# A change to a kernel

A Trainium2 kernel in raw Bass for eight cores. Each change is traced through the code before it is run; then its result is given, and at the end why.

## The inputs

From the reference program:

~~~python
D_MODEL = 1024
BATCH = 1
SEQ = 512
DEPTH = 2
CHUNK = 64
N_MIXERS = 2
N_A_LAYERS = (DEPTH + 1) // 2
N_B_LAYERS = DEPTH // 2
EPS = 1e-6
NEG_INF = -1e30
GMLP_CHUNK = 128
GMLP_FFN = 6 * D_MODEL
GMLP_HALF = GMLP_FFN // 2
GMLP_GROUPS = 8
GMLP_GROUP_WIDTH = GMLP_HALF // GMLP_GROUPS
HEAD_DIM = 64
N_Q_HEADS = D_MODEL // HEAD_DIM
N_KV_HEADS = 4
Q_PER_KV = N_Q_HEADS // N_KV_HEADS
Q_WIDTH = N_Q_HEADS * HEAD_DIM
KV_WIDTH = N_KV_HEADS * HEAD_DIM
WINDOW = 128
WINDOW_CHUNKS = WINDOW // CHUNK
ROPE_THETA = 10000.0
PEER_HEADS = 8
PEER_KEYS = 128
PEER_EXPERTS = PEER_KEYS * PEER_KEYS
PEER_QUERY_DIM = 256
PEER_HALF = PEER_QUERY_DIM // 2
PEER_TOPK = 16
PEER_TOKEN_BLOCK = 128
kernel_name = "hybrid_gmlp_swa_sink_peer_stream"
_drawn_inputs = setup_inputs
def setup_inputs(seed: int = 0) -> dict:
    key = jax.random.key(seed)
    ks = jax.random.split(key, 24)
    f32 = jnp.float32
    nrm = lambda k, shape, scale: jax.random.normal(k, shape, f32) * scale
    return {
        "x": nrm(ks[0], (BATCH, SEQ, D_MODEL), 1.0),
        "mix_norm_g": 1.0 + nrm(ks[1], (DEPTH, D_MODEL), 0.01),
        "ffn_norm_g": 1.0 + nrm(ks[2], (DEPTH, D_MODEL), 0.01),
        "gmlp_w_in": nrm(ks[3], (N_A_LAYERS, D_MODEL, GMLP_FFN), D_MODEL ** -0.5),
        "gmlp_b_in": nrm(ks[4], (N_A_LAYERS, GMLP_FFN), 0.01),
        "gmlp_ln_g": 1.0 + nrm(ks[5], (N_A_LAYERS, GMLP_HALF), 0.01),
        "gmlp_ln_b": nrm(ks[6], (N_A_LAYERS, GMLP_HALF), 0.01),
        "gmlp_w_s": nrm(ks[7], (N_A_LAYERS, GMLP_GROUPS, GMLP_CHUNK, GMLP_CHUNK), 0.5 * GMLP_CHUNK ** -0.5),
        "gmlp_b_s": 1.0 + nrm(ks[8], (N_A_LAYERS, GMLP_GROUPS, GMLP_CHUNK), 0.1),
        "gmlp_w_out": nrm(ks[9], (N_A_LAYERS, GMLP_HALF, D_MODEL), GMLP_HALF ** -0.5),
        "gmlp_b_out": nrm(ks[10], (N_A_LAYERS, D_MODEL), 0.01),
        "attn_w_qkv": nrm(ks[11], (N_B_LAYERS, D_MODEL, Q_WIDTH + 2 * KV_WIDTH), D_MODEL ** -0.5),
        "attn_b_qkv": nrm(ks[12], (N_B_LAYERS, Q_WIDTH + 2 * KV_WIDTH), 0.01),
        "attn_q_gain": 1.0 + nrm(ks[13], (N_B_LAYERS, HEAD_DIM), 0.01),
        "attn_k_gain": 1.0 + nrm(ks[14], (N_B_LAYERS, HEAD_DIM), 0.01),
        "attn_sinks": nrm(ks[15], (N_B_LAYERS, N_Q_HEADS), 0.5),
        "attn_w_o": nrm(ks[16], (N_B_LAYERS, Q_WIDTH, D_MODEL), Q_WIDTH ** -0.5),
        "attn_b_o": nrm(ks[17], (N_B_LAYERS, D_MODEL), 0.01),
        "peer_w_query": nrm(ks[18], (DEPTH, D_MODEL, PEER_HEADS * PEER_QUERY_DIM), D_MODEL ** -0.5),
        "peer_keys_1": nrm(ks[19], (DEPTH, PEER_KEYS, PEER_HALF), PEER_HALF ** -0.5),
        "peer_keys_2": nrm(ks[20], (DEPTH, PEER_KEYS, PEER_HALF), PEER_HALF ** -0.5),
        "peer_expert_u": nrm(ks[21], (DEPTH, PEER_EXPERTS, D_MODEL), D_MODEL ** -0.5),
        "peer_expert_v": nrm(ks[22], (DEPTH, PEER_EXPERTS, D_MODEL), PEER_HEADS ** -0.5),
    }
def setup_inputs(seed=0):
    import zlib
    import numpy as np
    out = dict(_drawn_inputs(seed))
    spreads = {}
    factors = {'gmlp_ln_g': 4.025,
     'gmlp_ln_b': 4.073,
     'attn_b_qkv': 3.53,
     'attn_q_gain': 8.0,
     'attn_k_gain': 8.0,
     'attn_sinks': 8.0,
     'attn_b_o': 3.815}
    for name, (base, spread) in spreads.items():
        noise = np.random.default_rng([zlib.crc32(name.encode()), seed]).standard_normal(out[name].shape)
        drawn = base * np.exp(spread * noise) if base else spread * noise
        out[name] = __import__('jax').numpy.asarray(drawn.astype(out[name].dtype))
    for name, factor in factors.items():
        out[name] = (out[name] * factor).astype(out[name].dtype)
    return out
~~~

## The kernel

This version passes the check below. Parts that the changes do not touch are left out, as marked.

~~~python
from contextlib import ExitStack
import concourse.bass as bass
import numpy as np
from concourse import mybir
ALU = mybir.AluOpType
ACT = mybir.ActivationFunctionType
F32 = mybir.dt.float32
BF16 = mybir.dt.bfloat16
U32 = mybir.dt.uint32
AX_X = mybir.AxisListType.X
P = 128
CORES = 8
SEQ = 512
D = 1024
KT = D // P
OWN = SEQ // CORES
HALF = 3072
GROUPS = 8
FT = HALF // P
FT_GROUP = FT // GROUPS
HD = 64
SLOTS = 8
QK_HEADS = SLOTS + 4
PH = 8
TOPK = 16
NKEYS = 128
EXPERTS = NKEYS * NKEYS
EPS = 1e-6
NEG = -1e30
LOWEST = -3.0e38
CH = 4096
NV = NU = NOUT = HALF // 512
C_V, C_U, C_OUT = 0, NV, NV + NU
NSPLIT = NV + NU + NOUT
ROWSUM_AFTER = 4
D_Q0, D_KV, D_Q, D_WO, D_Q1 = 0, 4, 5, 7, 9
NDIRECT = 13
CHUNKS = NSPLIT + NDIRECT
RAW = 4
WSP = 3
U_RING, V_RING, DIAGS = 8, 6, 8
ARENA = 18504
ROUNDS = [PH, PH // 2]
PIECE = TOPK // 2
WEIGHED = TOPK // 4
AHEAD = 2
COL_GAIN, COL_UB, COL_LNG, COL_LNB, NCOLS = 0, 32, 56, 80, 104
def build(nc, x_main, x_prev, stream, columns, rows, v_bias, mix_main, mix_prev, b_s, peer_gain, keys,
          u_table0, v_table0, u_table1, v_table1, qkv_bias, qk_gain, rope, key_mask, sinks, out):
    u_tables, v_tables = [u_table0, u_table1], [v_table0, v_table1]
    with ExitStack() as ctx:
        def sb(name, shape, dt=F32):
            return ctx.enter_context(nc.sbuf_tensor(name, shape, dt))
        sems = {}
        def sem(name):
            if name not in sems:
                sems[name] = ctx.enter_context(nc.semaphore(name))
            return sems[name]
        xres = sb("xres", [P, D])
        raw = [sb(f"raw{b}", [P, CH]) for b in range(RAW)]
        wsp = [sb(f"wsp{b}", [P, CH]) for b in range(WSP)]
        cols = sb("cols", [P, NCOLS])
        bias_row = sb("bias_row", [1, D])
        gain_b = sb("gain_b", [P, D])
        spread_row = gain_b[0:1, :]
        ident = sb("ident", [P, P])
        twin = sb("twin", [P, P])
        ones = sb("ones", [P, P])
        iota16 = sb("iota16", [P, TOPK])
        epsilon = sb("epsilon", [P, 1])
        keysT = sb("keysT", [P, 2, 2, NKEYS])
        small = sb("small", [P, 64])
        junk = sb("junk", [P, D])
        arena = sb("arena", [P, ARENA])
        acc = ctx.enter_context(nc.psum_tensor("acc", [P, D], F32))
        mid = ctx.enter_context(nc.psum_tensor("mid", [P, D], F32))
        pb = {i: ctx.enter_context(nc.psum_tensor(f"bank{i}", [P, 512], F32)) for i in range(4, 8)}
        accs = [acc[:, 0:512], acc[:, 512:1024]]
        mids = [mid[:, 0:512], mid[:, 512:1024]]
        class Area:
            def __init__(self):
                self.at = 0
            def take(self, words, dt=F32):
                a = arena[:, self.at:self.at + words]
                self.at += words
                assert self.at <= ARENA, self.at
                return a if dt == F32 else a.bitcast(dt)
        a = Area()
        vm = a.take(HALF)
        ve = a.take(NV * 256).rearrange("p (c n) -> p c n", c=NV)
        u_T = a.take(HALF).rearrange("p (f t) -> p f t", f=FT)
        vbias = a.take(HALF)
        mix_add = vbias.rearrange("p (f t) -> p f t", f=FT)
        wm = a.take(1024).rearrange("p (g i) -> p g i", g=GROUPS)
        wp = a.take(1024).rearrange("p (g i) -> p g i", g=GROUPS)
        rowsum = a.take(1024).rearrange("p (g i) -> p g i", g=GROUPS)
        bs_b = a.take(1024).rearrange("p (g i) -> p g i", g=GROUPS)
        hT = [a.take(512, BF16).rearrange("p (k t) -> p k t", k=KT) for _ in range(2)]
        heT = [a.take(256, BF16).rearrange("p (k t) -> p k t", k=KT) for _ in range(2)]
        yf = [a.take(512) for _ in range(2)]
        y_T = [[a.take(256, BF16).rearrange("p (f t) -> p f t", f=4) for _ in range(2)] for _ in range(2)]
        bn_m = a.take(36).rearrange("p (c s) -> p c s", c=NV)
        bn_e = a.take(36).rearrange("p (c s) -> p c s", c=NV)
        xe = vm[0:OWN, 0:D]
        xn, xen = u_T.rearrange("p f t -> p (f t)")[:, 0:D], u_T.rearrange("p f t -> p (f t)")[0:OWN, D:2 * D]
        hTf = u_T.rearrange("p f t -> p (f t)")[:, 2 * D:3 * D].rearrange("p (k t) -> p k t", k=KT)
        heTf = vm[:, D:D + 512].rearrange("p (k t) -> p k t", k=KT)
        a = Area()
        u_rows = [a.take(D) for _ in range(U_RING)]
        v_rows = [a.take(D) for _ in range(V_RING)]
        diag = [a.take(P) for _ in range(DIAGS)]
        xT = a.take(D)
        q_T = a.take(2 * 256).rearrange("p (b n) -> p b n", b=2)
        q_rows = [a.take(256) for _ in range(2)]
        expert = a.take(P, U32).rearrange("p (r k) -> p r k", r=PH)
        dots = a.take(P).rearrange("p (r k) -> p r k", r=PH)
        gates = a.take(P).rearrange("p (r k) -> p r k", r=PH)
        best = a.take(P).rearrange("p (r k) -> p r k", r=PH)
        spare = junk[:, 0:256].rearrange("p (s n) -> p s n", s=2)
        cand = junk[:, 256:512]
        spare_c = junk[:, 512:768]
        routing = sb("routing", [P, 232])
        topv = routing[:, 0:32].rearrange("p (s k) -> p s k", s=2)
        topi = routing[:, 32:64].bitcast(U32).rearrange("p (s k) -> p s k", s=2)
        topf = routing[:, 64:96].rearrange("p (s k) -> p s k", s=2)
        bestp = routing[:, 96:112].bitcast(U32)
        place = routing[:, 112:128].bitcast(U32).rearrange("p (s k) -> p s k", s=2)
        placef = routing[:, 144:160]
        chosen = routing[:, 176:192].rearrange("p (s k) -> p s k", s=2)
        hot = junk[:, 768:1024].rearrange("p (k j) -> p k j", j=TOPK)
        nbest = routing[:, 208:216]
        gsum = routing[:, 216:224]
        grec = routing[:, 224:232]
        a = Area()
        bqkv = a.take(1024)
        rope_c = a.take(QK_HEADS * HD).rearrange("p (h d) -> p h d", d=HD)
        rope_s = a.take(QK_HEADS * HD).rearrange("p (h d) -> p h d", d=HD)
        mask = a.take(512)
        sink = a.take(SLOTS)
        qkg = a.take(2 * HD).rearrange("p (s d) -> p s d", s=2)
        rope_t = a.take(2 * HD).rearrange("p (s d) -> p s d", s=4)
        assert a.at <= U_RING * D
        qkv = a.take(1024)
        turned = a.take(QK_HEADS * HD)
        t_c = a.take(QK_HEADS * HD)
        t_s = a.take(QK_HEADS * HD)
        squares = a.take(QK_HEADS * HD)
        qk_T = a.take(768).rearrange("p (b t) -> p b t", b=6)
        prob = a.take(1024).rearrange("p (r b k) -> p r b k", r=2, b=4)
        prob_T = a.take(1024).rearrange("p (r b t) -> p r b t", r=2, b=4)
        attn_T = a.take(512).rearrange("p (z b t) -> p z b t", z=2, b=4)
        x1c = a.take(512)
        head_ss, head_rt, head_rs = a.take(12), a.take(12), a.take(12)
        smax, nmax, ssum, esink, srec = (a.take(8) for _ in range(5))
        assert a.at <= (U_RING + V_RING) * D
        x2c = xres[:, 0:512]
        ss, root, rstd = small[:, 0:8], small[:, 8:16], small[:, 16:24]
        mv_m, mv_e = small[:, 24:26], small[:, 26:28]
        mean_e, dev_e, sd, rs = small[:, 28:29], small[:, 29:30], small[:, 30:32], small[:, 32:34]
        raw_loaded = [sem(f"raw_loaded{b}") for b in range(RAW)]
        wide_loaded = [sem(f"wide_loaded{b}") for b in range(WSP)]
        hi_done, lo_done = sem("hi_done"), sem("lo_done")
        split_used = sem("split_used")
        class Chain:
            def __init__(self, eng, name):
                self.eng, self.sem, self.n = eng, sem(name), 0
            def link(self, ins):
                ins.then_inc(self.sem, 1)
                self.n += 1
                self.eng.wait_ge(self.sem, self.n)
        def direct_place(i):
            b = i % (RAW + WSP)
            if b < RAW:
                r = (NSPLIT + b) % RAW
                before = (NSPLIT + b - r) // RAW
                return raw[r], raw_loaded[r], before + i // (RAW + WSP)
            return wsp[b - RAW], wide_loaded[b - RAW], i // (RAW + WSP)
        def direct(i, inner):
            return direct_place(i)[0][:, :].rearrange("p (k n) -> p k n", n=inner)
        def parts(c):
            w = wsp[c % WSP]
            return [w[:, 0:CH // 2].bitcast(BF16), w[:, CH // 2:CH].bitcast(BF16)]
        def mix_bank(c, f):
            bank = pb[4 + c % 2] if f // 2 else mids[c % 2]
            return bank[:, P * (f % 2):P * (f % 2) + P]
        block = ctx.enter_context(nc.Block())
        @block.sync
# ... lines 188 to 244 left out
        def _(pool):
            pool.dma_start(cols[:, :], columns).then_inc(sem("cols_loaded"), 16)
            nc.gpsimd.memset(ident[:, :], 0.0).then_inc(sem("pool_chain"), 1)
            nc.gpsimd.memset(twin[:, :], 0.0).then_inc(sem("pool_chain"), 1)
            nc.gpsimd.memset(ones[:, :], 1.0).then_inc(sem("ones_ready"), 1)
            pool.wait_ge(sem("pool_chain"), 2)
            nc.gpsimd.affine_select(out=ident[:, :], in_=ident[:, :], pattern=[[-1, P]], compare_op=ALU.not_equal,
                                    fill=1.0, base=0, channel_multiplier=1).then_inc(sem("ident_ready"), 1)
            for n, base in enumerate((0, OWN, -OWN)):
# ... lines 254 to 256 left out
            nc.gpsimd.iota(iota16[:, :], [[1, TOPK]], base=0, channel_multiplier=0,
                           allow_small_or_imprecise_dtypes=True).then_inc(sem("iota_ready"), 1)
            pool.wait_ge(raw_loaded[2], 16)
            pool.dma_start(wm, mix_main).then_inc(sem("mix_loaded"), 16)
            pool.dma_start(wp, mix_prev).then_inc(sem("mix_loaded"), 16)
            pool.dma_start(bias_row[:, :], rows[0:1, :]).then_inc(sem("rows_loaded"), 16)
            pool.dma_start(keysT[:, :, :, :], keys).then_inc(sem("keys_loaded"), 16)
            pool.wait_ge(sem("row_spread"), 2)
            pool.dma_start(spread_row[:, :], peer_gain[0:1, :]).then_inc(sem("gain_loaded0"), 16)
# ... lines 266 to 285 left out
            def rotation_tables():
                pool.wait_ge(sem("rope_loaded"), 32)
                for w, heads in enumerate((slice(0, SLOTS), slice(SLOTS, QK_HEADS))):
                    n = heads.stop - heads.start
                    for side in range(2):
                        at = slice(HD // 2 * side, HD // 2 * (side + 1))
                        g = qkg[:, w, at].unsqueeze(1).broadcast_to([P, n, HD // 2])
                        for t, table in enumerate((rope_c, rope_s)):
                            angle = rope_t[:, 2 * w + t, :].unsqueeze(1).broadcast_to([P, n, HD // 2])
                            nc.gpsimd.tensor_tensor(table[:, heads, at], g, angle, ALU.mult).then_inc(sem("rope_ready"), 1)
            def gathers(layer):
                n, rounds = f"{layer}", ROUNDS[layer]
                def gather_u(r, k):
                    g = r * TOPK + k
                    if k % PIECE == 0:
                        pool.wait_ge(sem("expert_ready" + n), g // PIECE + 1)
                    if g >= U_RING:
                        pool.wait_ge(sem("dot_done" + n), g - U_RING + 1)
                    pool.indirect_dma_start(u_rows[g % U_RING], None, u_tables[layer],
                                            bass.IndirectOffsetOnAxis(ap=expert[:, r, k:k + 1], axis=0)) \
                        .then_inc(sem(f"u_loaded{g % U_RING}"), 16)
                def gather_v(r, k):
                    g = r * TOPK + k
                    if g >= V_RING:
                        pool.wait_ge(sem("row_added" + n), g - V_RING + 1)
                    pool.indirect_dma_start(v_rows[g % V_RING], None, v_tables[layer],
                                            bass.IndirectOffsetOnAxis(ap=expert[:, r, k:k + 1], axis=0)) \
                        .then_inc(sem(f"v_loaded{g % V_RING}"), 16)
# ... lines 314 to 327 left out
        def _(act):
            chain = Chain(act, "act_chain")
            link = chain.link
            def split_hi(c, halves=(0, 1)):
                if c >= WSP:
                    act.wait_ge(split_used, c - WSP + 1)
                for h in halves:
                    if c == 0 and h == 0:
                        act.wait_ge(sem("first_half_loaded"), 16)
                    else:
                        act.wait_ge(raw_loaded[c % RAW], 16 * (c // RAW + 1))
                    at = slice(CH // 2 * h, CH // 2 * h + CH // 2)
                    nc.scalar.copy(parts(c)[0][:, at], raw[c % RAW][:, at]).then_inc(hi_done, 1)
            def first_norm():
# ... lines 342 to 357 left out
                for half in range(2):
                    act.wait_ge(sem("row_spread"), half + 1)
                    nc.scalar.copy(bs_b[:, 4 * half:4 * half + 4, :].rearrange("p g i -> p (g i)"), accs[half]) \
                        .then_inc(sem("bs_ready"), 1)
            def gmlp():
                for c in range(NV):
                    split_hi(c + WSP)
                    if c == ROWSUM_AFTER + 1:
                        act.wait_ge(sem("rowsum_mm"), 1)
                        for half in range(2):
                            nc.scalar.copy(rowsum[:, 4 * half:4 * half + 4, :].rearrange("p g i -> p (g i)"), accs[half]) \
                                .then_inc(sem("rowsum_ready"), 1)
                    act.wait_ge(sem("v_biased"), 3 * c + 1)
# ... lines 371 to 374 left out
                def y_hi(c):
                    act.wait_ge(sem("y_ready"), c + 1)
                    if c >= 2:
                        act.wait_ge(split_used, C_OUT + c - 1)
                    nc.scalar.copy(y_T[c % 2][0].rearrange("p f t -> p (f t)"), yf[c % 2]).then_inc(sem("y_hi"), 1)
# ... lines 380 to 427 left out
            def queries(layer):
                for r in range(AHEAD):
                    query(layer, r)
            def expert_weights(layer):
                n, rounds = f"{layer}", ROUNDS[layer]
                def gate_exp(r):
                    act.wait_ge(sem("best_ready" + n), r + 1)
                    nc.scalar.activation(gates[:, r, :], best[:, r, :], ACT.Exp, bias=nbest[:, r:r + 1],
                                         scale=rstd[:, 2 + 2 * layer:3 + 2 * layer], accum_out=gsum[:, r:r + 1]).then_inc(sem("gate_exp" + n), 1)
                gate_exp(0)
                for i in range(TOPK // WEIGHED * rounds):
                    r, k0 = WEIGHED * i // TOPK, WEIGHED * i % TOPK
                    at = slice(k0, k0 + WEIGHED)
                    if k0 == 0 and r + AHEAD < rounds:
                        query(layer, r + AHEAD)
                    act.wait_ge(sem("dot_done" + n), WEIGHED * (i + 1))
                    nc.scalar.activation(dots[:, r, at], dots[:, r, at], ACT.Gelu_apprx_tanh).then_inc(sem("dot_gelu" + n), 1)
                    if k0 == PIECE and r + 1 < rounds:
                        gate_exp(r + 1)
                    act.wait_ge(sem("weight_ready" + n), i + 1)
                    for k in range(k0, k0 + WEIGHED):
# ... lines 449 to 451 left out
                        m = P if layer == 0 else OWN
                        same = ident if layer == 0 else twin
                        nc.scalar.activation(diag[g % DIAGS][:, 0:m], same[:, 0:m], ACT.Copy,
                                             scale=dots[:, r, k:k + 1]).then_inc(sem("diag_ready" + n), 1)
            def attention():
                act.wait_ge(sem("x1_ready"), 2)
                nc.scalar.activation(junk[:, :], xres[:, :], ACT.Square, accum_out=ss[:, 3:4]).then_inc(sem("attn_ss"), 1)
                act.wait_ge(sem("attn_ss"), 1)
                nc.scalar.activation(root[:, 3:4], ss[:, 3:4], ACT.Sqrt, scale=1.0 / D, bias=epsilon[:, 0:1])
                act.wait_ge(sem("attn_twin"), 1)
                nc.scalar.activation(root[:, 5:6], mids[0][:, 0:1], ACT.Sqrt, scale=1.0 / D,
                                     bias=epsilon[:, 0:1]).then_inc(sem("attn_root"), 1)
                for n in range(3):
                    at = slice(4 * n, 4 * n + 4)
                    act.wait_ge(sem("qkv_ready"), n + 1)
                    w = slice(HD * at.start, HD * at.stop)
                    nc.scalar.activation(squares[:, w], qkv[:, w], ACT.Square).then_inc(sem("heads_squared"), 1)
                    act.wait_ge(sem("head_ss"), n + 1)
                    nc.scalar.activation(head_rt[:, at], head_ss[:, at], ACT.Sqrt, scale=1.0 / HD,
                                         bias=epsilon[:, 0:1]).then_inc(sem("head_root"), 1)
                act.wait_ge(sem("q_tr"), 1)
                nc.scalar.copy(qk_T[:, 0:4, :].rearrange("p b t -> p (b t)"), pb[4][:, :]).then_inc(sem("q_T"), 1)
                act.wait_ge(sem("k_tr"), 1)
                nc.scalar.copy(qk_T[:, 4:6, :].rearrange("p b t -> p (b t)"), pb[5][:, 0:256]).then_inc(sem("k_T"), 1)
                for r in range(2):
                    act.wait_ge(sem("max_ready"), r + 1)
                    for b in range(4):
                        i = 4 * r + b
                        nc.scalar.activation(prob[:, r, b, :], mids[r][:, P * b:P * b + P], ACT.Exp, scale=HD ** -0.5,
                                             bias=nmax[:, i:i + 1], accum_out=ssum[:, i:i + 1])
                    nc.scalar.activation(esink[:, 4 * r:4 * r + 4], esink[:, 4 * r:4 * r + 4], ACT.Exp) \
                        .then_inc(sem("prob_exp"), 1)
                for r in range(2):
                    act.wait_ge(sem("prob_tr"), r + 1)
                    nc.scalar.copy(prob_T[:, r, :, :].rearrange("p b t -> p (b t)"), pb[4 + r][:, :]) \
                        .then_inc(sem("prob_T"), 1)
                for z, bank in enumerate((pb[6], mids[0])):
                    act.wait_ge(sem("pv_mm"), z + 1)
                    nc.scalar.copy(attn_T[:, z, :, :].rearrange("p b t -> p (b t)"), bank[:, 0:256]).then_inc(sem("attn_T"), 1)
# ... lines 491 to 502 left out
        def _(dve):
            chain = Chain(dve, "dve_chain")
            link = chain.link
            def split_lo(c, halves=(0, 1)):
                for h in halves:
                    dve.wait_ge(hi_done, 2 * c + h + 1)
                    at = slice(CH // 2 * h, CH // 2 * h + CH // 2)
                    nc.vector.tensor_tensor(parts(c)[1][:, at], raw[c % RAW][:, at], parts(c)[0][:, at],
                                            ALU.subtract).then_inc(lo_done, 1)
            def gain_tiles(j, k0, n, tok):
                return cols[:, COL_GAIN + KT * j + k0:COL_GAIN + KT * j + k0 + n].unsqueeze(2).broadcast_to([P, n, tok])
# ... lines 514 to 534 left out
            def v_stats(c):
                dve.wait_ge(sem("v_gelu"), 2 * c + 2)
                nc.vector.bn_stats(bn_m[:, c, :], vm[:, 512 * c:512 * c + 512])
                return nc.vector.bn_stats(bn_e[:, c, :], ve[:, c, :])
            def gmlp():
# ... lines 540 to 558 left out
                def y(c, between=None):
# ... lines 560 to 564 left out
                    for f in range(4):
                        ft = 4 * c + f
                        last = nc.vector.scalar_tensor_tensor(
                            y_[:, P * f:P * f + P], mix_bank(c, f),
                            cols[:, COL_LNG + ft:COL_LNG + ft + 1], mix_add[:, ft, :], ALU.mult, ALU.add)
                    last.then_inc(sem("mix_scaled"), 1)
                    dve.wait_ge(sem("mix_scaled"), c + 1)
                    dve.wait_ge(sem("u_ready"), 4 * c + 4)
# ... lines 573 to 609 left out
            def add_acc(done, name):
                for half in range(2):
                    at = slice(512 * half, 512 * half + 512)
                    dve.wait_ge(sem(done), half + 1)
                    nc.vector.tensor_tensor(xres[:, at], xres[:, at], accs[half], ALU.add).then_inc(sem(name), 1)
            def transposed(name, j):
                x_ = xT.rearrange("p (k t) -> p k t", k=KT)
                for half in range(2):
                    dve.wait_ge(sem(name + "_tr"), half + 1)
                    nc.vector.tensor_tensor(x_[:, 4 * half:4 * half + 4, :],
                                            pb[4 + half][:, :].rearrange("p (k t) -> p k t", k=4),
                                            gain_tiles(j, 4 * half, 4, P), ALU.mult).then_inc(sem(name + "_T"), 1)
            def peer_rstd(layer):
                n, col = f"{layer}", 2 + 2 * layer
                dve.wait_ge(sem("peer_root" + n), 1)
                nc.vector.reciprocal(rstd[:, col:col + 1], root[:, col:col + 1]).then_inc(sem("rstd_ready" + n), 1)
# ... lines 626 to 637 left out
            def route(layer, r):
# ... lines 639 to 643 left out
                for s in range(2):
                    last = nc.vector.max(topv[:, s, first], scores[s])
                link(last)
                for s in range(2):
                    last = nc.vector.match_replace(left[s], topv[:, s, first], scores[s], LOWEST)
                last.then_inc(sem("rest_ready"), 1)
                for s in range(2):
                    last = nc.vector.max_index(topi[:, s, first], topv[:, s, first], scores[s])
                last.then_inc(sem("score_used" + n), 1)
                dve.wait_ge(sem("rest_ready"), routed)
                for s in range(2):
                    last = nc.vector.max(topv[:, s, second], left[s])
                link(last)
                nc.vector.tensor_tensor(cand.rearrange("p (a b) -> p a b", a=TOPK),
                                        topv[:, 0, :].unsqueeze(2).broadcast_to([P, TOPK, TOPK]),
                                        topv[:, 1, :].unsqueeze(1).broadcast_to([P, TOPK, TOPK]), ALU.add) \
                    .then_inc(sem("cand_ready"), 1)
                for s in range(2):
                    last = nc.vector.max_index(topi[:, s, second], topv[:, s, second], left[s])
                last.then_inc(sem("places_ready"), 1)
                dve.wait_ge(sem("cand_ready"), routed)
                def pick(at):
# ... lines 666 to 688 left out
            def retrieve(layer):
# ... lines 690 to 694 left out
                for r in range(rounds):
                    for k in range(TOPK):
# ... lines 697 to 708 left out
                        nc.vector.scalar_tensor_tensor(dots[:, r, at], dots[:, r, at], grec[:, r:r + 1], gates[:, r, at],
                                                       ALU.mult, ALU.mult).then_inc(sem("weight_ready" + n), 1)
                        if k == PIECE - 1 and r + 1 < rounds:
                            route(layer, r + 1)
            def attention():
                transposed("x1", 2)
                dve.wait_ge(sem("attn_root"), 1)
                nc.vector.reciprocal(rstd[:, 3:4], root[:, 3:4])
                link(nc.vector.reciprocal(rstd[:, 5:6], root[:, 5:6]))
                dve.wait_ge(sem("attn_loaded"), 16 * 4)
                def rotated(n, at):
                    w = slice(HD * at.start, HD * at.stop)
                    heads = at.stop - at.start
                    def view(t):
                        return t[:, w].rearrange("p (h d) -> p h d", d=HD)
                    half = HD // 2
                    nc.vector.tensor_tensor(view(t_c), view(qkv), rope_c[:, at, :], ALU.mult)
                    link(nc.vector.tensor_tensor(view(t_s), view(qkv), rope_s[:, at, :], ALU.mult))
                    nc.vector.tensor_tensor(view(turned)[:, :, 0:half], view(t_c)[:, :, 0:half], view(t_s)[:, :, half:],
                                            ALU.subtract)
                    nc.vector.tensor_tensor(view(turned)[:, :, half:], view(t_c)[:, :, half:], view(t_s)[:, :, 0:half],
                                            ALU.add)
                    dve.wait_ge(sem("heads_squared"), n + 1)
                    nc.vector.tensor_reduce(head_ss[:, at], view(squares), AX_X, ALU.add).then_inc(sem("head_ss"), 1)
                    dve.wait_ge(sem("head_root"), n + 1)
                    link(nc.vector.reciprocal(head_rs[:, at], head_rt[:, at]))
                    nc.vector.tensor_tensor(view(turned), view(turned),
                                            head_rs[:, at].unsqueeze(2).broadcast_to([P, heads, HD]), ALU.mult) \
                        .then_inc(sem("turned"), 1)
                dve.wait_ge(sem("rope_ready"), 8)
                for h, bank in enumerate((pb[7], pb[5])):
                    at = slice(256 * h, 256 * h + 256)
                    dve.wait_ge(sem("q_proj"), h + 1)
                    nc.vector.scalar_tensor_tensor(qkv[:, at], bank[:, 0:256], rstd[:, 5:6], bqkv[:, at],
                                                   ALU.mult, ALU.add).then_inc(sem("qkv_ready"), 1)
                    dve.wait_ge(sem("qkv_ready"), h + 1)
                    rotated(h, slice(4 * h, 4 * h + 4))
                dve.wait_ge(sem("kv_mm"), 1)
                nc.vector.scalar_tensor_tensor(qkv[:, 512:768], pb[6][:, 0:256], rstd[:, 3:4], bqkv[:, 512:768],
                                               ALU.mult, ALU.add).then_inc(sem("qkv_ready"), 1)
                dve.wait_ge(sem("qkv_ready"), 3)
                rotated(2, slice(SLOTS, QK_HEADS))
                dve.wait_ge(sem("qk_mm"), 1)
                for r in range(2):
                    at = slice(4 * r, 4 * r + 4)
                    link(nc.vector.tensor_reduce(smax[:, at], mids[r].rearrange("p (b k) -> p b k", b=4), AX_X, ALU.max))
                    link(nc.vector.scalar_tensor_tensor(smax[:, at], smax[:, at], HD ** -0.5, sink[:, at], ALU.mult, ALU.max))
                    nc.vector.tensor_tensor(esink[:, at], sink[:, at], smax[:, at], ALU.subtract)
                    nc.vector.tensor_scalar(nmax[:, at], smax[:, at], -1.0, None, ALU.mult).then_inc(sem("max_ready"), 1)
                for r in range(2):
                    at = slice(4 * r, 4 * r + 4)
                    dve.wait_ge(sem("prob_exp"), r + 1)
                    link(nc.vector.tensor_tensor(ssum[:, at], ssum[:, at], esink[:, at], ALU.add))
                    link(nc.vector.reciprocal(srec[:, at], ssum[:, at]))
                    nc.vector.tensor_tensor(prob[:, r, :, :], prob[:, r, :, :],
                                            srec[:, at].unsqueeze(2).broadcast_to([P, 4, P]), ALU.mult) \
                        .then_inc(sem("prob_ready"), 1)
                dve.wait_ge(sem("kv_mm"), 2)
                nc.vector.scalar_tensor_tensor(qkv[:, 768:1024], accs[0][:, 0:256], rstd[:, 3:4], bqkv[:, 768:1024],
                                               ALU.mult, ALU.add).then_inc(sem("qkv_ready"), 1)
                dve.wait_ge(sem("wo_mm"), 1)
                dve.wait_ge(sem("x1c_loaded"), 32)
                nc.vector.tensor_tensor(x2c, x1c[:, :], pb[7][:, :], ALU.add).then_inc(sem("x2_ready"), 1)
            def x2_transposed():
                dve.wait_ge(sem("x2_tr"), 1)
                g = cols[:, COL_GAIN + 3 * KT:COL_GAIN + 4 * KT].rearrange("p (z b) -> p b z", z=2)
                for z in range(2):
                    last = nc.vector.tensor_tensor(
                        xT[:, 0:512].rearrange("p (b z t) -> p b z t", b=4, z=2)[:, :, z, :],
                        pb[4][:, :].rearrange("p (b z t) -> p b z t", b=4, z=2)[:, :, z, :],
                        g[:, :, z].unsqueeze(2).broadcast_to([P, 4, OWN]), ALU.mult)
                last.then_inc(sem("x2_T"), 1)
            nc.vector.memset(epsilon[:, :], EPS).then_inc(sem("epsilon_ready"), 1)
            first_norm()
# ... lines 783 to 794 left out
            dve.wait_ge(sem("peer_out1"), 1)
            nc.vector.tensor_tensor(x2c, x2c, accs[0], ALU.add).then_inc(sem("out_ready"), 1)
        @block.tensor
        def _(pe):
            HIGH, LOW = ((0, 0), (1, 0)), ((0, 1),)
            def first_norm():
                pe.wait_ge(sem("ident_ready"), 1)
                pe.wait_ge(sem("xn_ready"), 1)
                for half in range(2):
                    for k in range(4):
                        f = 4 * half + k
                        last = nc.tensor.transpose(mids[half][:, P * k:P * k + P], xn[:, P * f:P * f + P], ident[:, :])
                    last.then_inc(sem("hT_tr"), 1)
                pe.wait_ge(sem("xn_ready"), 2)
                for f in range(KT):
                    last = nc.tensor.transpose(pb[4][:, OWN * f:OWN * f + OWN], xen[:, P * f:P * f + P],
                                               ident[0:OWN, 0:OWN])
                last.then_inc(sem("hT_tr"), 1)
            def spread(loaded):
                pe.wait_ge(sem(loaded), 16)
                for half in range(2):
                    nc.tensor.matmul(accs[half], ones[0:1, :], spread_row[0:1, 512 * half:512 * half + 512],
                                     start=True, stop=True).then_inc(sem("row_spread"), 1)
            def mix_sums():
                pe.wait_ge(sem("mix_folded"), 2)
                pe.wait_ge(sem("bs_ready"), 2)
                for half in range(2):
                    at = slice(4 * half, 4 * half + 4)
                    last = nc.tensor.matmul(accs[half], ones[:, :], rowsum[:, at, :].rearrange("p g i -> p (g i)"),
                                            start=True, stop=True)
                last.then_inc(sem("rowsum_mm"), 1)
            def v_chunk(c):
                bank, bank_e = mids[c % 2], pb[4 + c % 2]
# ... lines 828 to 830 left out
                for i, (a_, b) in enumerate(HIGH + LOW):
                    for k in range(KT):
                        if k % 4 == 0:
                            pe.wait_ge(lo_done if b else hi_done, 2 * (C_V + c) + k // 4 + 1)
                            if c == 0:
                                pe.wait_ge(sem("hT_lo" if a_ else "hT_hi"), k // 4 + 1)
                        mm = nc.tensor.matmul(bank, hT[a_][:, k, :], w[b][:, k, :],
                                              start=i == 0 and k == 0, stop=i == 2 and k == KT - 1)
                mm.then_inc(sem("v_mm"), 1)
                if c == 0:
                    pe.wait_ge(sem("hT_lo"), 3)
                for first, combos in ((True, HIGH), (False, LOW)):
                    for k in range(KT):
                        for i, (a_, b) in enumerate(combos):
                            for z in range(2):
                                mm = nc.tensor.matmul(bank_e[OWN * z:OWN * z + OWN, 0:256], heT[a_][:, k, :],
                                                      w[b][:, k, 256 * z:256 * z + 256],
                                                      start=first and k == 0 and i == 0, stop=not first and k == KT - 1)
                mm.then_inc(split_used, 1)
            def u_chunk(c):
                bank = pb[6 + c % 2]
                if c >= 2:
                    pe.wait_ge(sem("u_ready"), 4 * (c - 1))
                w = [p_.rearrange("p (k n) -> p k n", n=512) for p_ in parts(C_U + c)]
                pe.wait_ge(lo_done, 2 * (C_U + c) + 2)
                for f in range(4):
                    at = slice(P * f, P * f + P)
                    for k in range(KT):
                        for i, (a_, b) in enumerate(HIGH + LOW):
                            mm = nc.tensor.matmul(bank[:, at], w[b][:, k, at], hT[a_][:, k, :],
                                                  start=k == 0 and i == 0, stop=k == KT - 1 and i == 2)
                mm.then_inc(split_used, 1)
            def mix(c):
                if c >= 2:
                    pe.wait_ge(sem("mix_scaled"), c - 1)
                pe.wait_ge(sem("vn_ready"), c + 2)
                for f in range(4):
                    ft, z = 4 * c + f, f // 2
                    g = ft // FT_GROUP
                    rows_ = slice(OWN * z, OWN * z + OWN)
                    nc.tensor.matmul(mix_bank(c, f), vm[:, P * ft:P * ft + P], wm[:, g, :], start=True, stop=False)
                    mm = nc.tensor.matmul(mix_bank(c, f), ve[rows_, c, P * (f % 2):P * (f % 2) + P], wp[rows_, g, :],
                                          start=False, stop=True)
                mm.then_inc(sem("mix_mm"), 1)
            def out_chunk(c):
                w = [p_.rearrange("p (f n) -> p f n", n=D) for p_ in parts(C_OUT + c)]
                if c == 0:
                    pe.wait_ge(sem("rows_loaded"), 16)
                    pe.wait_ge(sem("rowsum_ready"), 2)
                    for half in range(2):
                        nc.tensor.matmul(accs[half], ones[0:1, :], bias_row[0:1, 512 * half:512 * half + 512],
                                         start=True, stop=False)
                pe.wait_ge(sem("y_lo"), c + 1)
                pe.wait_ge(lo_done, 2 * (C_OUT + c) + 2)
                for half in range(2):
                    for f in range(4):
                        for i, (a_, b) in enumerate(HIGH + LOW):
                            mm = nc.tensor.matmul(accs[half], y_T[c % 2][a_][:, f, :], w[b][:, f, 512 * half:512 * half + 512],
                                                  start=False, stop=c == NOUT - 1 and f == 3 and i == 2)
                    if c == NOUT - 1:
                        mm.then_inc(sem("gmlp_out"), 1)
                if c < NOUT - 1:
                    mm.then_inc(split_used, 1)
            def gmlp():
                for c in range(NV):
                    v_chunk(c)
                    if c == ROWSUM_AFTER:
                        mix_sums()
                for c in range(NU):
                    if c == NU - 1:
                        mix(0)
                    u_chunk(c)
                    if c == 1:
                        pe.wait_ge(sem("twin_ready"), 3)
                        pe.wait_ge(sem("e_mean"), 1)
                        nc.tensor.matmul(pb[4][:, 0:2], twin[:, :], mv_e, start=True, stop=True).then_inc(sem("e_mean_twin"), 1)
                    if c == 2:
                        pe.wait_ge(sem("e_dev"), 1)
                        nc.tensor.matmul(pb[4][:, 2:3], twin[:, :], dev_e, start=True, stop=True).then_inc(sem("e_var"), 1)
                mix(1)
                for c in range(NOUT):
                    if c + 2 < NOUT:
                        mix(c + 2)
                    out_chunk(c)
            def transpose_rows(ready, name):
                for half in range(2):
                    pe.wait_ge(sem(ready), half + 1)
                    for k in range(4):
                        f = 4 * half + k
                        last = nc.tensor.transpose(pb[4 + half][:, P * k:P * k + P], xres[:, P * f:P * f + P], ident[:, :])
                    last.then_inc(sem(name + "_tr"), 1)
            def wait_direct(i):
                _b, loaded, before = direct_place(i)
                pe.wait_ge(loaded, 16 * (before + 1))
            def query(layer, r):
                n, bank = f"{layer}", pb[4 + r % 2]
                if layer == 0:
                    x_ = xT.rearrange("p (k t) -> p k t", k=KT)
                    wait_direct(D_Q0 + r // 2)
                    w = direct(D_Q0 + r // 2, 512)
                    for s in range(2):
                        at = 256 * (r % 2) + P * s
                        for k in range(KT):
                            if r == 0 and s == 0 and k % 4 == 0:
                                pe.wait_ge(sem("x0_T"), k // 4 + 1)
                            mm = nc.tensor.matmul(bank[:, P * s:P * s + P], w[:, k, at:at + P], x_[:, k, :],
                                                  start=k == 0, stop=k == KT - 1)
                    mm.then_inc(sem("q_mm0"), 1)
                else:
                    x_ = xT[:, 0:512].rearrange("p (b z t) -> p b z t", b=4, z=2)
                    wait_direct(D_Q1 + r)
                    w = direct(D_Q1 + r, 512)
                    for k in range(KT):
                        for z in range(2):
                            mm = nc.tensor.matmul(bank[OWN * z:OWN * z + OWN, 0:256], x_[:, k % 4, k // 4, :],
                                                  w[:, k, 256 * z:256 * z + 256], start=k == 0, stop=k == KT - 1)
                    mm.then_inc(sem("q_mm1"), 1)
                    pe.wait_ge(sem("q_rows_ready"), r + 1)
                    for s in range(2):
                        mm = nc.tensor.transpose(bank[:, 256 + P * s:256 + P * s + P], q_rows[r % 2][:, P * s:P * s + P], ident[:, :])
                    mm.then_inc(sem("q_rows_tr"), 1)
                pe.wait_ge(sem("q_ready" + n), r + 1)
                if r >= 2:
                    pe.wait_ge(sem("score_used" + n), r - 1)
                for s in range(2):
                    mm = nc.tensor.matmul(pb[6 + r % 2][:, P * s:P * s + P], q_T[:, r % 2, P * s:P * s + P], keysT[:, layer, s, :],
                                          start=True, stop=True)
                mm.then_inc(sem("score_mm" + n), 1)
            def queries(layer):
                if layer == 0:
                    pe.wait_ge(sem("keys_loaded"), 16)
                else:
                    pe.wait_ge(sem("x2_T"), 1)
                for r in range(AHEAD):
                    query(layer, r)
                    if layer == 0 and r == 0:
                        spread("gain_loaded0")
                    if layer and r == 0:
                        for half in range(2):
                            rows_ = slice(OWN * half, OWN * half + OWN)
                            nc.tensor.matmul(mids[half], twin[rows_, :], x2c[rows_, :], start=True, stop=True) \
                                .then_inc(sem("x2_twin"), 1)
            def add_rows(layer):
                n, last = f"{layer}", ROUNDS[layer] * TOPK - 1
                for g in range(last + 1):
                    if g % TOPK == 0 and g // TOPK + AHEAD < ROUNDS[layer]:
                        query(layer, g // TOPK + AHEAD)
                    before = -(-(ROUNDS[0] * TOPK - g % V_RING) // V_RING) * layer
                    pe.wait_ge(sem("diag_ready" + n), g + 1)
                    pe.wait_ge(sem(f"v_loaded{g % V_RING}"), 16 * (before + g // V_RING + 1))
                    for half in range(2):
                        at = slice(OWN * half, OWN * half + OWN)
                        dst, weights = (accs[half], diag[g % DIAGS][:, :]) if layer == 0 else \
                            (accs[0][at, :], diag[g % DIAGS][:, 0:OWN])
                        mm = nc.tensor.matmul(dst, weights, v_rows[g % V_RING][:, 512 * half:512 * half + 512],
                                              start=g == 0, stop=g == last)
                        if g == last and (half or layer == 0):
                            mm.then_inc(sem("peer_out" + n), 1)
                    if g < last:
                        mm.then_inc(sem("row_added" + n), 1)
            def attention():
                transpose_rows("x1_ready", "x1")
                pe.wait_ge(sem("attn_ss"), 1)
                nc.tensor.matmul(mids[0][:, 0:1], twin[0:OWN, :], ss[0:OWN, 3:4], start=True, stop=True) \
                    .then_inc(sem("attn_twin"), 1)
                x_ = xT.rearrange("p (k t) -> p k t", k=KT)
                for i in range(2):
                    wait_direct(D_Q + i)
                for h, bank in enumerate((pb[7], pb[5])):
                    for k in range(KT):
                        if h == 0 and k % 4 == 0:
                            pe.wait_ge(sem("x1_T"), k // 4 + 1)
                        for z in range(2):
                            mm = nc.tensor.matmul(bank[OWN * z:OWN * z + OWN, 0:256], x_[:, k, 0:OWN],
                                                  direct(D_Q + z, 512)[:, k, 256 * h:256 * h + 256],
                                                  start=k == 0, stop=k == KT - 1)
                    mm.then_inc(sem("q_proj"), 1)
                def keys_or_values(bank, at):
                    w = direct(D_KV, 256)
                    for k in range(KT):
                        mm = nc.tensor.matmul(bank[:, 0:256], x_[:, k, :], w[:, at + k, :], start=k == 0, stop=k == KT - 1)
                    mm.then_inc(sem("kv_mm"), 1)
                wait_direct(D_KV)
                keys_or_values(pb[6], 0)
                pe.wait_ge(sem("mask_loaded"), 32)
                pe.wait_ge(sem("attn_root"), 1)
                for r in range(2):
                    for z in range(2):
                        at = slice(HD * r, HD * r + 1)
                        nc.tensor.matmul(mids[r][OWN * z:OWN * z + OWN, :], ones[at, 0:OWN], mask[at, :], start=True, stop=False)
                pe.wait_ge(sem("attn_row_loaded"), 16)
                pe.wait_ge(sem("qkv_ready"), 1)
                for z in range(2):
                    nc.tensor.matmul(pb[7][OWN * z:OWN * z + OWN, :], ones[0:1, 0:OWN],
                                     bias_row[0:1, 512 * z:512 * z + 512], start=True, stop=False)
                for b in range(4):
                    if b % 2 == 0:
                        pe.wait_ge(sem("turned"), b // 2 + 1)
                    mm = nc.tensor.transpose(pb[4][:, P * b:P * b + P], turned[:, P * b:P * b + P], ident[:, :])
                mm.then_inc(sem("q_tr"), 1)
                pe.wait_ge(sem("turned"), 3)
                for b in range(2):
                    at = HD * SLOTS + P * b
                    mm = nc.tensor.transpose(pb[5][:, P * b:P * b + P], turned[:, at:at + P], ident[:, :])
                mm.then_inc(sem("k_tr"), 1)
                pe.wait_ge(sem("k_T"), 1)
                pe.wait_ge(sem("q_T"), 1)
                for b in range(4):
                    for z in range(2):
                        for r in range(2):
                            rows_ = slice(HD * r, HD * r + HD)
                            mm = nc.tensor.matmul(mids[r][OWN * z:OWN * z + OWN, P * b:P * b + P],
                                                  qk_T[rows_, b, OWN * z:OWN * z + OWN], qk_T[rows_, 4 + z, :],
                                                  start=False, stop=b == 3)
                mm.then_inc(sem("qk_mm"), 1)
                pe.wait_ge(sem("values_loaded"), 16)
                keys_or_values(accs[0], KT)
                for r in range(2):
                    pe.wait_ge(sem("prob_ready"), r + 1)
                    for b in range(4):
                        mm = nc.tensor.transpose(pb[4 + r][:, P * b:P * b + P], prob[:, r, b, :], ident[:, :])
                    mm.then_inc(sem("prob_tr"), 1)
                pe.wait_ge(sem("qkv_ready"), 4)
                pe.wait_ge(sem("prob_T"), 2)
                for z, bank in enumerate((pb[6], mids[0])):
                    for r in range(2):
                        kv = HD * SLOTS + 256 + HD * (2 * z + r)
                        mm = nc.tensor.matmul(bank[HD * r:HD * r + HD, 0:256], qkv[:, kv:kv + HD],
                                              prob_T[:, r, :, OWN * z:OWN * z + OWN], start=True, stop=True)
                    mm.then_inc(sem("pv_mm"), 1)
                for i in range(2):
                    wait_direct(D_WO + i)
                for k in range(KT):
                    if k % 4 == 0:
                        pe.wait_ge(sem("attn_T"), k // 4 + 1)
                    for z in range(2):
                        mm = nc.tensor.matmul(pb[7][OWN * z:OWN * z + OWN, :], attn_T[:, k // 4, k % 4, :],
                                              direct(D_WO + z, 512)[:, k, :], start=False, stop=k == KT - 1)
                mm.then_inc(sem("wo_mm"), 1)
                pe.wait_ge(sem("x2_ready"), 1)
                for b in range(4):
                    mm = nc.tensor.transpose(pb[4][:, P * b:P * b + P], x2c[:, P * b:P * b + P], ident[:, :])
                mm.then_inc(sem("x2_tr"), 1)
                pe.wait_ge(sem("peer_ss1"), 1)
                nc.tensor.matmul(pb[5][:, 0:1], twin[:, :], ss[:, 4:5], start=True, stop=True).then_inc(sem("ss_twin1"), 1)
            first_norm()
            pe.wait_ge(sem("ones_ready"), 1)
            spread("bs_loaded")
            gmlp()
            transpose_rows("x0_ready", "x0")
            queries(0)
            add_rows(0)
            attention()
            queries(1)
            add_rows(1)
def kernel(**inputs):
    import concourse.bacc as bacc
    from concourse.bass_utils import run_bass_kernel_spmd
    def get(name):
        return np.asarray(inputs[name])
    def columns(w, n=512):
        return w.reshape(KT, P, -1, n).transpose(2, 1, 0, 3).reshape(-1, P, CH)
    order = np.array([8 * z + 4 * r + b for z in range(2) for b in range(4) for r in range(2)])
    q_cols = (order[:, None] * HD + np.arange(HD)[None, :]).ravel()
    width = order.size * HD
    stream = np.empty((CHUNKS, P, CH), np.float32)
    w_in = get("gmlp_w_in")[0]
    stream[C_V:C_V + NV] = columns(w_in[:, HALF:])
    stream[C_U:C_U + NU] = columns(w_in[:, :HALF])
    stream[C_OUT:C_OUT + NOUT] = get("gmlp_w_out")[0].reshape(NOUT, 4, P, D).transpose(0, 2, 1, 3).reshape(NOUT, P, CH)
    w_qkv, w_q = get("attn_w_qkv")[0], get("peer_w_query")
    at = NSPLIT
    stream[at + D_Q0:at + D_Q0 + 4] = columns(w_q[0])
    stream[at + D_KV] = np.concatenate(list(w_qkv[:, width:].reshape(KT, P, 2, 256).transpose(2, 1, 0, 3).reshape(2, P, CH // 2)), 1)
    stream[at + D_Q:at + D_Q + 2] = columns(w_qkv[:, q_cols])
    stream[at + D_WO:at + D_WO + 2] = columns(get("attn_w_o")[0][q_cols, :])
    pairs = w_q[1].reshape(D, 2, PH // 2, 256).transpose(0, 2, 1, 3).reshape(D, -1)
    stream[at + D_Q1:at + D_Q1 + 4] = columns(pairs)
    mix_g, ffn_g = get("mix_norm_g"), get("ffn_norm_g")
    b_in = get("gmlp_b_in")[0]
    def by_partition(v):
        return v.reshape(-1, P).T
    cols = np.concatenate([by_partition(v) for v in (mix_g[0], ffn_g[0], mix_g[1], ffn_g[1], b_in[:HALF],
                                                     get("gmlp_ln_g")[0], get("gmlp_ln_b")[0])], 1)
    b_qkv = get("attn_b_qkv")[0]
    keys = np.stack([get("peer_keys_1"), get("peer_keys_2")], 1).transpose(3, 0, 1, 2)
    shared = {
        "stream": stream,
        "columns": cols,
        "rows": np.stack([get("gmlp_b_out")[0], get("attn_b_o")[0]]),
        "v_bias": b_in[HALF:],
        "peer_gain": ffn_g,
        "keys": keys,
        "u_table0": get("peer_expert_u")[0], "v_table0": get("peer_expert_v")[0],
        "u_table1": get("peer_expert_u")[1], "v_table1": get("peer_expert_v")[1],
        "qkv_bias": np.stack([np.concatenate([b_qkv[:width][q_cols].reshape(2, -1)[z], b_qkv[width:]]) for z in range(2)]),
        "qk_gain": np.concatenate([get("attn_q_gain")[0], get("attn_k_gain")[0]]),
        "sinks": get("attn_sinks")[0].reshape(2, SLOTS),
    }
    shared = {k: np.ascontiguousarray(v) for k, v in shared.items()}
    x = get("x").reshape(CORES, OWN, D)
# ... lines 1132 to 1141 left out
        main, before = np.zeros((GROUPS, P, P), np.float32), np.zeros((GROUPS, OWN, P), np.float32)
# ... lines 1143 to 1169 left out
    args = [nc.dram_tensor(f"in_{k}", in_maps[0][f"in_{k}"].shape, F32, kind="ExternalInput").ap() for k in names]
    out = nc.dram_tensor("out", (OWN, D), F32, kind="ExternalOutput").ap()
# ... lines 1172 to 1175 left out
~~~

## The check

Each version is built for the chip and then run in the instruction-level simulator with its race detector on. The run must end, and the outputs must be finite and agree with the reference within bounds. A version can fail by a data race, a semaphore race, a deadlock, NaN or inf, wrong values, a read of memory that it has not written, or a refusal by the build. The simulator fills memory that was never written with NaN and refuses most reads of bytes that still belong to an earlier tile.

## Change 1, to the kernel above

~~~diff
--- before.py
+++ after.py
@@ -44,6 +44,7 @@
 PIECE = TOPK // 2
 WEIGHED = TOPK // 4
 AHEAD = 2
+FILLERS, BARE = 6, 8
 COL_GAIN, COL_UB, COL_LNG, COL_LNB, NCOLS = 0, 32, 56, 80, 104
 def build(nc, x_main, x_prev, stream, columns, rows, v_bias, mix_main, mix_prev, b_s, peer_gain, keys,
           u_table0, v_table0, u_table1, v_table1, qkv_bias, qk_gain, rope, key_mask, sinks, out):
@@ -970,6 +971,10 @@
                             rows_ = slice(OWN * half, OWN * half + OWN)
                             nc.tensor.matmul(mids[half], twin[rows_, :], x2c[rows_, :], start=True, stop=True) \
                                 .then_inc(sem("x2_twin"), 1)
+            def keep_warm():
+                spare_keys = keysT.rearrange("p l s n -> p (l s n)").bitcast(BF16)[:, 0:512]
+                for _ in range(FILLERS):
+                    nc.tensor.matmul(accs[1], ident[:, 0:OWN].bitcast(BF16), spare_keys, start=True, stop=True)
             def add_rows(layer):
                 n, last = f"{layer}", ROUNDS[layer] * TOPK - 1
                 for g in range(last + 1):
@@ -988,6 +993,8 @@
                             mm.then_inc(sem("peer_out" + n), 1)
                     if g < last:
                         mm.then_inc(sem("row_added" + n), 1)
+                    if layer and g <= last - BARE:
+                        keep_warm()
             def attention():
                 transpose_rows("x1_ready", "x1")
                 pe.wait_ge(sem("attn_ss"), 1)
~~~

### Trace

1. Hunk 1 adds `FILLERS, BARE = 6, 8`. Hunk 2 adds `keep_warm()`: six matmuls into `accs[1]` (`acc[:, 512:1024]`), stationary `ident[:, 0:OWN].bitcast(BF16)`, moving a BF16 view of `keysT`. It has no wait or increment. Hunk 3 calls it in `add_rows` when `layer and g <= last - BARE`, after the `row_added` increment.

2. Trip counts. In layer 0 the condition is false. In layer 1, `ROUNDS[1]` is 4, so `last` is 63 and the call runs for g = 0 to 55: 56 trips, 336 matmuls. At g = 0 `row_added1` becomes 1 and six fillers follow; at g = 30 it becomes 31 and six follow; at g = 55 it becomes 56 and the last six follow; g = 56 to 63 run bare. Fillers increment nothing, so `dot_done`, `diag_ready1`, `row_added1` and `peer_out1` keep their counts. No cycle can arise, because a filler waits for no other engine.

3. Shapes. `ident[:, 0:64]` in F32 is 256 bytes per partition, so BF16 gives [128, 128]. `keysT` is [128, 2, 2, 128] F32, 512 words, hence 1024 BF16; `[:, 0:512]` is words 0 to 255, the layer 0 keys. The output is [128, 512] F32, exactly one 2 KiB bank. K is 128, M is 128, N is 512, both operands are BF16 in SBUF and the destination is PSUM, so these dimensions are legal. `keysT.rearrange` is called on the tensor itself, where other places index `[:, :]` first; the described tensor notation includes a direct `rearrange`, which supports it.

4. Does the filler's `start=True` clear a live sum? The layer 1 sum lives in `accs[0][at, :]`, opened at g == 0 and closed at g == 63. The Trainium skill's PSUM page says the clearing covers the one 2 KiB bank holding the output, on the quadrants written. `accs[0]` is words 0 to 511 of `acc` and `accs[1]` is the next 512, so they are separate banks. The `has_written` bits of the open sum survive.

5. Who still reads `accs[1]`? `add_acc` reads both halves after layer 0, and `attention` on the tensor engine starts with `transpose_rows("x1_ready", "x1")`, waiting for counts 1 and 2. The call naming that semaphore is in left-out lines, but the printed `add_acc` takes the increment name after the read. Attention uses `accs[0]` for values; `queries(1)` uses `mids` for the twin; the final addition reads `accs[0]`. No printed layer 1 line reads `accs[1]`. For these fillers, whose stationary always starts at partition 0, PSUM collision would require another engine in that bank, not ordered against them; none is printed.

6. Are the sources written? `keysT` is loaded by DMA under `keys_loaded`, awaited in `queries(0)`; `ident` is awaited through `ident_ready` in `first_norm`. Neither has a later printed writer. Their bytes are initialised, and reads alone of these two SBUF tensors cannot race here.

7. What values do those bytes have as BF16? Identity words are 0.0 or 1.0; 1.0 is 0x3F800000, whose halves are 0x0000 and 0x3F80, so the stationary is finite: zeros and ones. The keys are normal draws times 128^-0.5, a factor that is not a power of two, so their low mantissa bits are broadly spread. Each F32 word yields its low half as a separate BF16 number. Bits 14 to 7 of that half are its exponent, all ones in about 1 word of 256.

8. Words 0 to 255 on 128 partitions are 32768 low halves, so about 128 of them decode as NaN, with about one infinity. Could the identity mask them? Each output sums all 128 products, and zero times NaN or infinity is NaN. So a bad element at one partition and column contaminates that output column on all 128 partitions. About 100 of the 256 low-half columns of `accs[1]` are expected to become NaN at the first filler, g = 0.

9. Does that reach `out`? Bank 1 has no later printed consumer, and `accs[0]` stays clean, so final values look right. The stated failures nevertheless include NaN, and an instruction that reads NaN operands and writes NaN is a non-finite value on the way. Whether an unread bank is examined is the remaining doubt.

10. Weighing: slots, semaphores, banks and accumulation close. The certain event is NaN in the fillers' BF16 operand and in `accs[1]`, independent of schedule. The forecast is failure by NaN on the way, with passing possible if only outputs are checked.

Verdict before the run: it produces NaN or inf (chance of passing: 36 in 100).

### Result

The version produced NaN or inf.

~~~text
NonfiniteError: keysT has 122 nan elements, 0.1861572265625%
~~~

## Trying a fix

Steps 7 and 8 found it: `spare_keys` reads the F32 keys as BF16, and 122 of its 65536 elements, the message's 0.186 percent, are NaN. The moving operand has to be finite as BF16; `ones`, whose halves are 0x0000 and 0x3F80, is, and lasts.

~~~diff
--- before.py
+++ after.py
@@ -973,7 +973,8 @@
                                 .then_inc(sem("x2_twin"), 1)
             def keep_warm():
-                spare_keys = keysT.rearrange("p l s n -> p (l s n)").bitcast(BF16)[:, 0:512]
                 for _ in range(FILLERS):
-                    nc.tensor.matmul(accs[1], ident[:, 0:OWN].bitcast(BF16), spare_keys, start=True, stop=True)
+                    for half in range(2):
+                        nc.tensor.matmul(accs[1][:, 256 * half:256 * half + 256], ident[:, 0:OWN].bitcast(BF16),
+                                         ones[:, :].bitcast(BF16), start=True, stop=True)
             def add_rows(layer):
                 n, last = f"{layer}", ROUNDS[layer] * TOPK - 1
~~~

`ones` gives 256 BF16 columns of 0.0 and 1.0, so two matmuls of 256 fill the same bank and every product is finite. The tensor engine has already waited for `ones_ready`. Both groups open and close at once, and the sum in `accs[0]` is in another bank. The count rises to 672 matmuls without semaphores. The risk left is an unprinted layer 1 reader of `accs[1]`, which looks unlikely. Chance of passing: 88 in 100.

The patched version passed the check.

The run confirms that the NaN objection is gone and that the outputs agree; nothing was run on a chip. The patch cures the fault, because every operand element is now finite. It keeps the 512-column coverage of `accs[1]`, and gives up one wide matmul per filler for two of 256 columns, 672 in all. Outside `keep_warm()`, no printed matmul reads float32 words as BF16. The forecast's remark on an unprinted reader of `accs[1]` rests on left-out lines.

## Why change 1 failed

The rule that decides the case is the message's: a non-finite operand of a matmul is refused, whether or not its product is ever used. A bitcast keeps the bits and converts nothing, so the low half of each float32 word becomes a number of its own. Before the change, the printed matmuls read `keysT` only as float32, in which every key is finite.

On a chip (not run), the NaN would go to `accs[1]`, which no printed line reads after the fillers. The final addition reads `accs[0]`, and the Trainium skill's PSUM page makes the clearing per bank, so the printed code points to a checker objection only.

The trace in hindsight. Steps 7 and 8 decided it. Step 8's "about 128 of them decode as NaN, with about one infinity" holds as an estimate; more closely, 128 is the count of all-ones exponents, so about 127 are NaN and one is infinity.

Step 9 left open whether an unread bank is examined. The message settles something nearer: the operand `keysT` was examined. Whether `accs[1]` would also be checked, and whether `out` would have been right in the failing version, was not run.

Step 5 leaned partly on left-out lines: no printed call gives `x1_ready` as the semaphore to increment, and `peer_mid` is not printed. The pass of the patched version, which still writes all of `accs[1]`, agrees with that step. The counts of 56 trips and 336 fillers in step 2 recount correctly, and the separate-bank argument of step 4 holds.

To carry over. When a dummy matmul borrows float32 data through a BF16 bitcast, decode the low 16 bits as a number of their own: random mantissas yield NaN in about 1 of 256 words, while constants such as 1.0 stay finite.
